# A change to a kernel

A Trainium2 kernel in raw Bass for eight cores. Each change is traced through the code before it is run; then its result is given, and at the end why.

## The inputs

From the reference program:

~~~python
D_MODEL = 1024
BATCH = 32
SEQ = 2048
DEPTH = 1
DEC_BATCH = 8
DEC_SEQ = 2048
PAST_LEN = 128
MLA_HEADS = 8
QK_NOPE = 128
QK_ROPE = 64
QK_HEAD = QK_NOPE + QK_ROPE
V_HEAD = 128
Q_LORA = 256
KV_LORA = 256
ROPE_THETA = 10000.0
Q_BLOCK = 128
CONV_DIM = 512
CONV_WIDTH = 31
D_FF = 4 * D_MODEL
EPS = 1e-6
IN_COLS = Q_LORA + KV_LORA + QK_ROPE + 2 * CONV_DIM + 2 * D_MODEL
SPLITS = [Q_LORA, Q_LORA + KV_LORA, Q_LORA + KV_LORA + QK_ROPE, Q_LORA + KV_LORA + QK_ROPE + 2 * CONV_DIM]
kernel_name = "gated_mla_conformer_encoder"
def setup_inputs(seed: int = 0) -> dict:
    key = jax.random.key(seed)
    ks = jax.random.split(key, 20)
    def w(k, shape, fan_in):
        return jax.random.normal(k, shape, jnp.float32) * (fan_in ** -0.5)
    def gain(k, shape):
        return 1.0 + 0.05 * jax.random.normal(k, shape, jnp.float32)
    def bias(k, shape):
        return 0.01 * jax.random.normal(k, shape, jnp.float32)
    L = DEPTH
    return {
        "x_prompt": jax.random.normal(ks[0], (BATCH, SEQ, D_MODEL), jnp.float32),
        "x_sample": jax.random.normal(ks[1], (DEC_BATCH, DEC_SEQ, D_MODEL), jnp.float32),
        "g_mix": gain(ks[2], (L, D_MODEL)),
        "w_in": w(ks[3], (L, D_MODEL, IN_COLS), D_MODEL),
        "g_q_lat": gain(ks[4], (L, Q_LORA)),
        "w_uq": w(ks[5], (L, Q_LORA, MLA_HEADS * QK_HEAD), Q_LORA),
        "g_kv_lat": gain(ks[6], (L, KV_LORA)),
        "w_ukv": w(ks[7], (L, KV_LORA, MLA_HEADS * (QK_NOPE + V_HEAD)), KV_LORA),
        "g_qk_q": gain(ks[8], (L, QK_HEAD)),
        "g_qk_k": gain(ks[9], (L, QK_HEAD)),
        "w_o_attn": w(ks[10], (L, MLA_HEADS * V_HEAD, D_MODEL), MLA_HEADS * V_HEAD),
        "w_dw": w(ks[11], (L, CONV_WIDTH, 1, CONV_DIM), CONV_WIDTH),
        "b_dw": bias(ks[12], (L, CONV_DIM)),
        "g_conv_ln": gain(ks[13], (L, CONV_DIM)),
        "b_conv_ln": bias(ks[14], (L, CONV_DIM)),
        "w_o_conv": w(ks[15], (L, CONV_DIM, D_MODEL), CONV_DIM),
        "w_out": w(ks[16], (L, D_MODEL, D_MODEL), D_MODEL),
        "g_ffn": gain(ks[17], (L, D_MODEL)),
        "w_ff1": w(ks[18], (L, D_MODEL, D_FF), D_MODEL),
        "w_ff2": w(ks[19], (L, D_FF, D_MODEL), D_FF),
    }
~~~

## The kernel

This version passes the check below. Parts that the changes do not touch are left out, as marked.

~~~python
import numpy as np
from contextlib import ExitStack
import concourse.bass as bass
import concourse.mybir as mybir
from concourse.bass_utils import run_bass_kernel_spmd
F32 = mybir.dt.float32
BF16 = mybir.dt.bfloat16
AF = mybir.ActivationFunctionType
ALU = mybir.AluOpType
D = 1024
H = 8
QKH = 192
# ... lines 13 to 19 left out
QB = 512
VS = 130
# ... lines 22 to 25 left out
class Op:
    __slots__ = ("eng", "fn", "waits", "sig", "sigval", "dma_key", "dma_val")
class Sched:
    ENGS = ("pe", "act", "dve", "pool", "sp")
    def __init__(self, nc, es, tag):
        self.nc = nc
        self.es = es
        self.tag = tag
        self.streams = {e: [] for e in self.ENGS}
        self.recs = {}
        self.dma_cnt = {}
        self.nops = 0
# ... lines 38 to 58 left out
    def _scan(self, reg, is_write, deps, eng=None):
        name, lo, hi, p0, p1 = reg
        rr = name == "psum"
        for r in self.recs.get(name, ()):
            if r[0] < hi and lo < r[1] and r[2] < p1 and p0 < r[3]:
                if is_write or r[5] or (rr and r[4].eng != eng):
                    kind = "raw" if (r[5] and not is_write) else "other"
                    prev = deps.get(r[4])
# ... lines 67 to 78 left out
    def add(self, eng, fn, reads=(), writes=(), dma_key=None):
# ... lines 80 to 94 left out
        for p, kind in deps.items():
            if p.dma_key is not None:
                waits.append(("dma", p.dma_key, 16 * self.dma_cnt[p.dma_key]))
# ... lines 98 to 107 left out
        if dma_key is not None:
            self.dma_cnt[dma_key] = self.dma_cnt.get(dma_key, 0) + 1
# ... lines 110 to 120 left out
        reads = [in_]
# ... lines 122 to 125 left out
        writes = [out] + ([accum] if accum is not None else [])
# ... lines 127 to 135 left out
        reads = [in0]
# ... lines 137 to 149 left out
        reads = [in0, in1]
# ... lines 151 to 154 left out
    def copy(self, eng, out, in_):
        if eng == "act":
            self.add("act", lambda e: e.activation(out=out, in_=in_, func=AF.Copy), reads=[in_], writes=[out])
        else:
            self.add(eng, lambda e: e.tensor_copy(out=out, in_=in_), reads=[in_], writes=[out])
    def memset(self, eng, out, val):
        self.add(eng, lambda e: e.memset(out, val), writes=[out])
    def dma(self, out, in_, key, reads=(), writes=(), slow=False, eng="sp"):
        kw = {"allow_slow_non_contiguous": True} if slow else {}
        self.add(eng, lambda e: e.dma_start(out=out, in_=in_, **kw), reads=reads, writes=writes, dma_key=key)
    def final_wait(self):
# ... lines 166 to 172 left out
        op.waits = [("dma", k, 16 * c) for k, c in self.dma_cnt.items()]
        self.streams["sp"].append(op)
    def emit(self):
# ... lines 176 to 187 left out
        def run(ename, eng):
            waited = {}
            for op in self.streams[ename]:
                for w in op.waits:
                    if w[0] == "dma":
# ... lines 193 to 196 left out
                    if val > waited.get(sid, 0):
# ... lines 198 to 206 left out
        with nc.Block() as block:
            @block.tensor
            def _(e):
                run("pe", e)
            @block.scalar
            def _(e):
                run("act", e)
            @block.vector
            def _(e):
                run("dve", e)
            @block.gpsimd
            def _(e):
                run("pool", e)
            @block.sync
            def _(e):
                run("sp", e)
class BufPool:
    def __init__(self, items):
        self.free = list(items)
    def get(self):
        assert self.free, "buffer pool exhausted (emission-order bug)"
        return self.free.pop(0)
    def put(self, x):
        self.free.append(x)
    def take(self, x):
# ... lines 232 to 234 left out
        raise AssertionError("requested buffer not free (emission-order bug)")
class WStream:
    def __init__(self, sch, ring, units):
        self.sch = sch
        self.ring = ring
        self.units = units
        self.R = ring.shape[1]
        self.freeslots = list(range(self.R))
        self.next_load = 0
        self.next_get = 0
        self.loaded = {}
    def pump(self):
        while self.freeslots and self.next_load < len(self.units):
            s = self.freeslots.pop(0)
            src, reg, ready = self.units[self.next_load]
            ready()
            n = src.shape[1]
            self.sch.dma(out=self.ring[:, s, 0:n], in_=src, key=("w", s), reads=[reg], writes=[self.ring[:, s, :]])
            self.loaded[self.next_load] = s
            self.next_load += 1
    def get(self):
        self.pump()
        i = self.next_get
        self.next_get += 1
        assert i in self.loaded, "weight ring too small for simultaneous units"
        s = self.loaded[i]
        return (i, self.ring[:, s, :])
    def done(self, h):
        s = self.loaded.pop(h[0])
        self.freeslots.append(s)
        self.pump()
UNITS = ([("Q1", 2048), ("A1", 2560), ("A20", 4096), ("A21", 4096), ("A3", 4096), ("UQ", 3072)]
         + [("M%d" % c, 3584) for c in range(8)] + [("O%d" % h, 4096) for h in range(2)]
         + [("F%d_%d" % (q, u), 4096) for q in range(2) for u in range(4)]
# ... lines 269 to 276 left out
class Flow:
    def __init__(self):
        self.T = 0.0
        self.heap = []
        self.flags = set()
        self.tick = None
# ... lines 283 to 288 left out
    def pop(self):
        assert self.heap, "nothing left to run (emission-order bug)"
# ... lines 291 to 294 left out
    def get(self, pool):
        while not pool.free:
            self.pop()
        return pool.get()
# ... lines 299 to 313 left out
    def merge(self, *streams):
        tot = [max(sum(c for c, _ in st), 1e-9) for st in streams]
# ... lines 316 to 331 left out
def build_program(nseq, S):
    NT = S // 128
    NB = S // QB
    NBLK = nseq * NB
    assert S % QB == 0
# ... lines 337 to 339 left out
    x_d = din("x", [nseq, S, D])
# ... lines 341 to 344 left out
    rope_d = din("rope", [128, 2, NT, 64])
    y_d = nc.dram_tensor("y", [nseq, S, D], F32, kind="ExternalOutput").ap()
    def scr(name, shape, dt=BF16):
        return nc.dram_tensor(name, list(shape), dt, kind="Internal").ap()
    sW = {n: scr("sW_" + n, [128, c]) for n, c in UNITS}
    sT = scr("sT", [2, 128, NT, 2, 64], F32)
    sK = [scr("sK%d" % p, [8, 128, S]) for p in range(2)]
    sV = [scr("sV%d" % p, [8, 128, NT * VS]) for p in range(2)]
    sU = [scr("sU%d" % p, [4, 128, S + 32]) for p in range(2)]
    sL = scr("sL", [NBLK, 128, 2 * QB])
    sX = scr("sX", [NBLK, 128, 8 * QB])
    def dreg(name, lo=0, hi=1):
        return ("dram_" + name, lo, hi, 0, 1)
    with ExitStack() as es:
# ... lines 359 to 361 left out
        SLOT = S + NT * VS + VS
        KTr = sb("KTr", [128, 2, S], BF16)
        kvr = sb("kvr", [128, 2, SLOT], BF16)
        rk = sb("rk", [128, 2, NT, 8], F32)
# ... lines 366 to 368 left out
        wuq = sb("wuq", [128, 3072], BF16)
        QTn = sb("QTn", [128, 8, QB], BF16)
        QTr = sb("QTr", [128, 8, QB], BF16)
# ... lines 372 to 380 left out
        W16 = sb("W16", [128, 4096 + 8 * 4 * VS], BF16)
# ... lines 382 to 405 left out
        Vst = W16[:, 4096:4096 + 8 * 4 * VS].rearrange("p (h t n) -> p h t n", h=8, n=VS)
# ... lines 407 to 409 left out
        prf = pring_v[:, :, :].rearrange("p a n -> p (a n)")
        tbq = prf[:, 0:1536]
        junkq = prf[:, 2048:2560]
        Kr = [kvr[:, p, 0:S] for p in range(2)]
        Vr = [kvr[:, p, S:S + NT * VS].rearrange("p (t n) -> p t n", n=VS) for p in range(2)]
        g_mix = cst[:, 0:8]
        g_ffn = cst[:, 8:16]
        g_ql = cst[:, 16:18]
        g_kvl = cst[:, 18:20]
        gqn = cst[:, 20:21]
        gkn = cst[:, 21:22]
        gln = cst[:, 22:26]
        bln = cst[:, 26:30]
        bdw = cst[:, 30:34]
        wdc = cst[:, 34:34 + 4 * CW].rearrange("p (i j) -> p i j", i=4)
        ss4 = st[:, 0:4]
        ssA4 = st[:, 8:12]
        ssQA = st[:, 16:24]
        sskpe = st[:, 24:28]
        ssk = st[:, 32:64].rearrange("p (t h) -> p t h", h=8)
        zk = st[:, 64:96].rearrange("p (t h) -> p t h", h=8)
        ssq = st[:, 96:128].rearrange("p (t h) -> p t h", h=8)
        rq = st[:, 160:192].rearrange("p (t h) -> p t h", h=8)
        lsum = st[:, 192:196]
        lssq = st[:, 196:200]
        lmean = st[:, 200:204]
        lmsq = st[:, 204:208]
        lvar = st[:, 208:212]
        rcp = st[:, 240:248].rearrange("p (a t) -> p a t", a=2)
        rs4 = st[:, 256:260]
        rsA4 = st[:, 264:268]
        rsQA = st[:, 272:280]
        lrs = st[:, 288:292]
        sch = Sched(nc, es, "m")
        pbank = [psum[:, i, :] for i in range(8)]
        pa = BufPool(pbank[0:5])
        pf = BufPool(pbank[5:8])
        pring = BufPool([pring_v[:, i, :] for i in range(8)])
        def wu(n):
            return (sW[n], dreg("W_" + n, 0, 4096), lambda: prep_upto(last_piece[n]))
        units = []
# ... lines 451 to 458 stand in the diff
            if i + NB < NBLK:
                units += uA[0:4]
            if i > 0:
                units += uF
            if i + NB < NBLK:
                units += uA[4:]
# ... lines 465 to 470 stand in the diff
        for name, c in UNITS:
            for c0 in range(0, c, 1024):
                pieces.append((name, c, c0, min(1024, c - c0)))
        NI, NO = len(stg_in), len(stg_out)
        prep_pos = [0]
        def prep_load(p):
# ... lines 477 to 489 stand in the diff
        def prep_upto(p):
            while prep_pos[0] - 2 < p and prep_pos[0] <= len(pieces):
                prep()
        def prep_all():
            prep_upto(len(pieces))
        def prep():
            p = prep_pos[0]
            prep_pos[0] += 1
            LK = NI - 1
            if p < len(pieces):
                if p == 0:
                    for k in range(LK):
                        prep_load(k)
                prep_cast(p)
            if 0 <= p - 1 < len(pieces):
                prep_store(p - 1)
            if p < len(pieces) and p + LK < len(pieces):
                prep_load(p + LK)
        sch.dma(out=xa[:, 0, :], in_=x_d[0, 0:128, :], key=("xa", 0), writes=[xa[:, 0, :]])
        sch.dma(out=xa[:, 1, :], in_=x_d[0, 128:256, :], key=("xa", 1), writes=[xa[:, 1, :]])
        sch.dma(out=cst[:], in_=gpk, key="cst", writes=[cst[:]])
        sch.memset("pool", mhalf[:], -0.5)
        sch.memset("pool", ident[:], 0.0)
        sch.add("pool", lambda e: e.affine_select(out=ident[:], in_=ident[:], compare_op=ALU.not_equal, fill=1.0,
                                                  base=0, pattern=[[-1, 128]], channel_multiplier=1),
                reads=[ident[:]], writes=[ident[:]])
        sch.memset("pool", identf[:], 0.0)
# ... lines 517 to 525 stand in the diff
            sch.dma(out=sU[p][:, :, 0:16].rearrange("i p n -> p i n"), in_=zv, key="uz",
                    reads=[krd[:]], writes=[dreg("U%d" % p, 0, 16)])
            sch.dma(out=sU[p][:, :, S + 16:S + 32].rearrange("i p n -> p i n"), in_=zv, key="uz",
                    reads=[krd[:]], writes=[dreg("U%d" % p, S + 16, S + 32)])
        sch.ts("dve", cst[:, 34:34 + 4 * CW], cst[:, 34:34 + 4 * CW], 0.5, ALU.mult)
        sch.ts("dve", cst[:, 22:30], cst[:, 22:30], 0.5, ALU.mult)
        tcs = gm[:, :, :].rearrange("p a n -> p (a n)")[:, 0:2 * NT * 64].rearrange("p (c t d) -> p c t d", c=2, d=64)
        tqk = x1buf[:, :, :].rearrange("p a n -> p (a n)")[:, 0:4 * NT * 64].rearrange("p (q t c d) -> p q t c d", q=2, c=2, d=64)
        gro = th[:, :, 0:64]
        sch.dma(out=tcs, in_=rope_d, key="tcs", writes=[gm[:]])
        for qi, gvec in enumerate((g_qk_q, g_qk_k)):
            sch.dma(out=gro[:, 2 * qi, :], in_=gvec[128:192].partition_broadcast(128), key="gro", writes=[th[:]])
            sch.dma(out=gro[:, 2 * qi + 1, 0:32], in_=gvec[160:192].partition_broadcast(128), key="gro", writes=[th[:]])
            sch.dma(out=gro[:, 2 * qi + 1, 32:64], in_=gvec[128:160].partition_broadcast(128), key="gro", writes=[th[:]])
        for qi in (1, 0):
            for cs in range(2):
                sch.tt("dve", tqk[:, qi, :, cs, :], tcs[:, cs, :, :],
                       gro[:, 2 * qi + cs:2 * qi + cs + 1, :].broadcast_to([128, NT, 64]), ALU.mult)
            sch.dma(out=sT[qi], in_=tqk[:, qi, :, :, :], key=("tqk", qi), reads=[x1buf[:]], writes=[dreg("T%d" % qi)])
        tbk = [latn[:, :, :].rearrange("p a n -> p (a n)"), latq[:, :, :].rearrange("p a n -> p (a n)")]
        M1 = 0.216
        T1 = 0.056
        fl = Flow()
        later = fl.later
        def gT(g, n):
            return g.rearrange("p (k o) -> p k o", o=1).broadcast_to([128, n, 128])
        def norm_chain(xin, ss, rs, t, dst, g, end=None):
            def a():
                sch.act(junk[:, :], xin, AF.Square, accum=ss[:, t:t + 1])
                later(1.5, b)
            def b():
                sch.rsqrt(rs[:, t:t + 1], ss[:, t:t + 1], 1.0 / D, EPS, mhalf[:, 0:1])
                later(1.3, c)
            def c():
                sch.ts("dve", xn[:, t % 2, :], xin, rs[:, t:t + 1], ALU.mult)
                later(1.3, d)
            def d():
                bT = fl.get(pf)
                bTb = bT.bitcast(BF16)
                for k in range(8):
                    sch.tr(bTb[:, k * 128:(k + 1) * 128], xn[:, t % 2, k * 128:(k + 1) * 128], ident[:])
                fl.T += 8 * T1
                later(0.2, lambda: e(bT, bTb))
            def e(bT, bTb):
                sch.tt("dve", dst[:, :, t * 128:(t + 1) * 128], bTb.rearrange("p (k n) -> p k n", n=128), gT(g, 8), ALU.mult)
                pf.put(bT)
                if end is not None:
                    end()
            a()
        def xa_load(j, t):
            if j == 0 and t < 2:
                return
            s, b = divmod(j, NB)
            r0 = b * QB + t * 128
            sch.dma(out=xa[:, t % 2, :], in_=x_d[s, r0:r0 + 128, :], key=("xa", t % 2), writes=[xa[:, t % 2, :]])
        def norm_A(j):
            out = []
            def first():
                xa_load(j, 0)
                xa_load(j, 1)
            for t in range(4):
                def end(t=t):
                    fl.flags.add(("nt", j, t))
                    if t < 2:
                        xa_load(j, t + 2)
                    if t == 3:
                        sch.dma(out=sX[j], in_=xTA[:, :, :].rearrange("p k n -> p (k n)"), key="sx",
                                reads=[xTA[:]], writes=[dreg("X%d" % j)])
                        fl.flags.add(("nA", j))
                def go(t=t, end=end):
                    if t >= 2:
                        fl.need(("nt", j, t - 2))
# ... lines 598 to 604 stand in the diff
            L = []
            z = {}
            def begin():
                fl.need(("nA", j))
                sch.dma(out=tabsK[:], in_=sT[1][:, b * 4:(b + 1) * 4, :, :], key="tabk", reads=[dreg("T1")], writes=[tabsK[:]])
                z["q"] = W.get()
                z["a"] = W.get()
                z["bky"] = fl.get(pf)
            L.append((0.0, begin))
            def lat1(t):
                bk = z[t] = fl.get(pf)
                w = z["q"][1]
                for k in range(8):
                    sch.mm(bk[:, 0:256], xTA[:, k, t * 128:(t + 1) * 128], w[:, k * 256:(k + 1) * 256], k == 0, k == 7)
            def lat2(t):
                bk = z[t]
                bky = z["bky"]
                w = z["a"][1]
                for k in range(8):
                    sch.mm(bk[:, 256:512], xTA[:, k, t * 128:(t + 1) * 128], w[:, k * 320:k * 320 + 256], k == 0, k == 7)
                for k in range(8):
                    sch.mm(bky[:, t * 64:(t + 1) * 64], xTA[:, k, t * 128:(t + 1) * 128], w[:, k * 320 + 256:(k + 1) * 320], k == 0, k == 7)
                if t == 3:
                    W.done(z["q"])
                    W.done(z["a"])
                later(5.2 * M1 + 0.2, lambda: lat3(t))
            def lat3(t):
                bk = z[t]
                sch.act(junk[:, 0:256], bk[:, 0:256], AF.Square, accum=ssQA[:, 2 * t:2 * t + 1])
                sch.act(junk[:, 256:512], bk[:, 256:512], AF.Square, accum=ssQA[:, 2 * t + 1:2 * t + 2])
                sch.act(junk[:, 512:576], z["bky"][:, t * 64:(t + 1) * 64], AF.Square, accum=sskpe[:, t:t + 1])
                later(1.2, lambda: lat4(t))
            def lat4(t):
                sch.rsqrt(rsQA[:, 2 * t:2 * t + 2], ssQA[:, 2 * t:2 * t + 2], 1.0 / KVL, EPS, mhalf[:, 0:2])
                later(1.3, lambda: lat5(t))
            def lat5(t):
                bk = z[t]
                sch.ts("dve", latq[:, t, :], bk[:, 0:256], rsQA[:, 2 * t:2 * t + 1], ALU.mult)
                sch.ts("dve", latn[:, t, :], bk[:, 256:512], rsQA[:, 2 * t + 1:2 * t + 2], ALU.mult)
                pf.put(bk)
# ... lines 645 to 647 left out
            for t in range(4):
                L.append((4 * M1, lambda t=t: lat1(t)))
                L.append((5.2 * M1, lambda t=t: lat2(t)))
# ... lines 651 to 663 left out
            def conv_g(p):
                if p % 2 == 0:
                    z["c"] = W.get()
                w = z["c"][1]
                bg = fl.get(pf)
# ... lines 669 to 675 left out
            def conv_a(p):
                w = z["c"][1]
                ba = fl.get(pf)
                for k in range(8):
                    o = ((p % 2 * 2) * 8 + k) * 128
                    sch.mm(ba[:, :], w[:, o:o + 128], xTA[:, k, :], k == 0, k == 7)
                if p % 2 == 1:
                    W.done(z["c"])
                def ev():
                    sch.stt(ust[:, p, :], gsb[:, p % 2, :], 1.0, ba[:, :], ALU.add, ALU.mult)
                    pf.put(ba)
                    sch.dma(out=sU[par][p, :, 16 + tok0:16 + tok0 + QB], in_=ust[:, p, :], key=("us", p),
                            reads=[ust[:, p, :]], writes=[("dram_U%d" % par, 16 + tok0, 16 + tok0 + QB, p, p + 1)])
                    if p == 3:
                        fl.flags.add(("A1", j))
                later(8 * M1 + 0.2, ev)
            def lat_T(t):
                fl.need(("krope", j))
                bT = fl.get(pf)
                bTb = bT.bitcast(BF16)
                sch.tr(bTb[:, 0:128], latn[:, t, 0:128], ident[:])
                sch.tr(bTb[:, 128:256], latn[:, t, 128:256], ident[:])
                sch.tr(bTb[:, 256:384], latq[:, t, 0:128], ident[:])
                sch.tr(bTb[:, 384:512], latq[:, t, 128:256], ident[:])
                sch.tr(bTb[:, 512:640], krd[:, t, :], ident[:])
                c = slice(t * 128, (t + 1) * 128)
                def ev():
                    sch.tt("dve", latT[:, :, c], bTb[:, 0:256].rearrange("p (c n) -> p c n", n=128), gT(g_kvl, 2), ALU.mult)
                    sch.tt("dve", qlst[:, :, c], bTb[:, 256:512].rearrange("p (c n) -> p c n", n=128), gT(g_ql, 2), ALU.mult)
                    sch.copy("act", KTr[:, par, tok0 + t * 128:tok0 + (t + 1) * 128], bTb[:, 512:640])
                    pf.put(bT)
                    if t == 3:
                        sch.dma(out=sL[j], in_=qlst[:, :, :].rearrange("p c n -> p (c n)"), key="ql",
                                reads=[qlst[:]], writes=[dreg("L%d" % j)])
                        fl.flags.add(("latT", j))
                later(5 * T1 + 0.2, ev)
            for p in range(4):
                L.append((8 * M1, lambda p=p: conv_g(p)))
                if p >= 2:
                    L.append((5 * T1, lambda p=p: lat_T(2 * (p - 2))))
                L.append((8 * M1, lambda p=p: conv_a(p)))
# ... lines 717 to 723 stand in the diff
            z = {}
            L = []
            def begin():
                fl.need(("latT", j))
                sch.memset("pool", Vst[:, :, :, 128:VS], 1.0)
                z["kv"] = W.get()
            L.append((0.0, begin))
            def kv_k(t, hf):
                w = z["kv"][1]
                bk = fl.get(pf)
                for c in range(2):
                    sch.mm(bk[:, :], latT[:, c, t * 128:(t + 1) * 128],
                           w[:, c * 2048 + hf * 512:c * 2048 + (hf + 1) * 512], c == 0, c == 1)
                def ev():
                    for h in range(4):
                        sch.act(junk[:, h * 128:(h + 1) * 128], bk[:, h * 128:(h + 1) * 128], AF.Square,
                                accum=ssk[:, t, hf * 4 + h:hf * 4 + h + 1])
                    sch.copy("dve", tbk[t % 2][:, hf * 512:(hf + 1) * 512], bk[:, :])
                    pf.put(bk)
                    if hf == 1:
                        fl.flags.add(("k", j, t))
                later(2 * M1 + 0.2, ev)
            def kv_v(t, hf):
                w = z["kv"][1]
                bk = fl.get(pf)
                for c in range(2):
                    sch.mm(bk[:, :], latT[:, c, t * 128:(t + 1) * 128],
                           w[:, c * 2048 + 1024 + hf * 512:c * 2048 + 1024 + (hf + 1) * 512], c == 0, c == 1)
                if t == 3 and hf == 1:
                    W.done(z["kv"])
                def ev():
                    sch.copy("act", Vst[:, hf * 4:(hf + 1) * 4, t, 0:128], bk.rearrange("p (h n) -> p h n", n=128))
                    pf.put(bk)
                    if t == 3 and hf == 1:
                        sch.dma(out=sV[par][:, :, b * 4 * VS:(b + 1) * 4 * VS].rearrange("h p n -> p h n"),
                                in_=Vst.rearrange("p h t n -> p h (t n)"), key="vs",
                                reads=[Vst], writes=[dreg("V%d" % par, b, b + 1)])
                        fl.flags.add(("V", j))
                later(2 * M1 + 0.2, ev)
            def kv_back(t):
                fl.need(("k", j, t))
                bT = fl.get(pf)
# ... lines 766 to 768 left out
                def ev():
# ... lines 770 to 773 left out
                    if t == 3:
                        sch.dma(out=sK[par][:, :, tok0:tok0 + QB].rearrange("h p n -> p h n"), in_=Kst, key="ks",
                                reads=[Kst], writes=[dreg("K%d" % par, b, b + 1)])
                        fl.flags.add(("K", j))
                later(8 * T1 + 0.2, ev)
            for t in range(4):
                L.append((2 * M1, lambda t=t: kv_k(t, 0)))
                L.append((2 * M1, lambda t=t: kv_v(t, 0)))
                L.append((2 * M1, lambda t=t: kv_k(t, 1)))
                L.append((2 * M1, lambda t=t: kv_v(t, 1)))
                if t > 0:
                    L.append((8 * T1, lambda t=t: kv_back(t - 1)))
            L.append((8 * T1, lambda: kv_back(3)))
            return L
        def load_xTc(j):
            sch.dma(out=xTc[:, :, :].rearrange("p k n -> p (k n)"), in_=sX[j], key="xtc",
                    reads=[dreg("X%d" % j)], writes=[xTc[:]])
        def load_x1(j):
            s, b = divmod(j, NB)
            for t in range(4):
                r0 = b * QB + t * 128
                sch.dma(out=x1buf[:, t, :], in_=x_d[s, r0:r0 + 128, :], key=("x1", t), writes=[x1buf[:, t, :]])
        def stage_C(j, nxtA, nxtC):
            s, b = divmod(j, NB)
            tok0 = b * QB
            L = []
            z = {}
            nA_first, nA = norm_A(nxtA) if nxtA is not None else (None, [])
            for c in range(8):
                def ga(c=c):
                    z["w"] = W.get()
# ... lines 805 to 811 left out
                    bk = fl.get(pf)
# ... lines 813 to 818 left out
                def ao():
                    fl.need(("attn", j))
                    w = z["w"][1]
                    bk = fl.get(pf)
# ... lines 823 to 828 left out
                def gc():
                    w = z["w"][1]
                    bk = fl.get(pf)
# ... lines 832 to 837 left out
                def co(c=c):
                    fl.need(("uact", j))
                    w = z["w"][1]
                    bk = fl.get(pf)
                    for k in range(4):
                        sch.mm(bk[:, :], w[:, (8 + k) * 128:(9 + k) * 128], uact[:, k, :], k == 0, k == 3)
                    W.done(z["w"])
                    def ev():
                        sch.stt(mtmp[:, 1, :], gsb[:, 1, :], 1.0, bk[:, :], ALU.add, ALU.mult)
                        pf.put(bk)
                        later(0.9, ev2)
                    def ev2():
                        sch.tt("pool", mT[:, c, :], mtmp[:, 0, :], mtmp[:, 1, :], ALU.add)
                        if c == 7:
                            fl.flags.add(("mT", j))
                    later(4 * M1 + 0.2, ev)
                L += [(8 * M1, ga), (8 * M1, gc), (8 * M1, ao), (4 * M1, co)]
                if c >= 3 and nA:
                    L.append(nA.pop(0))
            L += nA
            def outp(t, hf):
                if t == 0 and hf == 0:
                    fl.need(("mT", j))
                    z["o"] = [W.get(), W.get()]
                bk = fl.get(pf)
                w = z["o"][hf][1]
                for k in range(8):
                    sch.mm(bk[:, :], mT[:, k, t * 128:(t + 1) * 128], w[:, k * 512:(k + 1) * 512], k == 0, k == 7)
                if t == 3 and hf == 1:
                    W.done(z["o"][0])
                    W.done(z["o"][1])
                def ev():
                    v = x1buf[:, t, hf * 512:(hf + 1) * 512]
                    sch.stt(v, bk[:, :], 0.5, v, ALU.mult, ALU.add)
                    pf.put(bk)
                    if hf == 1:
                        later(0.9, ev2)
                def ev2():
                    def end():
                        if t == 3:
                            fl.flags.add(("n2", j))
                    norm_chain(x1buf[:, t, :], ss4, rs4, t, xTc, g_ffn, end)
                later(8 * M1 + 0.2, ev)
            for t in range(4):
# ... lines 882 to 888 stand in the diff
                if m == 0:
                    if q == 0 and u == 0:
                        fl.need(("n2", j))
                    z["f"] = W.get()
                w = z["f"][1]
                bk = fl.get(pf)
                for k in range(8):
                    sch.mm(bk[:, :], w[:, k * 512 + m * 128:k * 512 + (m + 1) * 128], xTc[:, k, :], k == 0, k == 7)
                if m == 3:
                    W.done(z["f"])
                    if q == 1 and u == 3 and nxtC is not None:
                        load_xTc(nxtC)
                def ev():
                    if m % 2 == 0:
                        sch.act(mtmp[:, (m // 2) % 2, :], bk[:, :], AF.Relu)
                        sch.act(hT[:, u * 4 + m, :], mtmp[:, (m // 2) % 2, :], AF.Square)
                    else:
                        sch.act(mtmp[:, (m // 2) % 2, :], bk[:, :], AF.Relu)
                        sch.tt("pool", hT[:, u * 4 + m, :], mtmp[:, (m // 2) % 2, :], mtmp[:, (m // 2) % 2, :], ALU.mult)
                    pf.put(bk)
                    fl.flags.add(("h", j, q, u * 4 + m))
                later(8 * M1 + 0.2, ev)
            def ff2(q, hf, t, kk2):
                if hf == 0 and t == 0:
                    for k in range(8):
                        fl.need(("h", j, q, kk2 * 8 + k))
                if t == 0 and kk2 == 0:
                    z["g"] = [W.get(), W.get()]
                if kk2 == 0:
                    z["b"] = fl.get(pf)
                bk = z["b"]
                w = z["g"][kk2][1]
                for kk in range(8):
                    k = kk2 * 8 + kk
                    sch.mm(bk[:, :], hT[:, k, t * 128:(t + 1) * 128], w[:, kk * 512:(kk + 1) * 512], k == 0, k == 15)
                if kk2 == 0:
                    return
                if t == 3:
                    W.done(z["g"][0])
                    W.done(z["g"][1])
                def ev():
# ... lines 930 to 932 left out
                    if q == 1 and hf == 1:
                        r0 = tok0 + t * 128
                        sch.dma(out=y_d[s, r0:r0 + 128, :], in_=x1buf[:, t, :], key=("y", t), reads=[x1buf[:, t, :]])
# ... lines 936 to 938 left out
            for q in range(2):
                for u in range(4):
                    for m in range(4):
                        L.append((8 * M1, lambda q=q, u=u, m=m: ff1(q, u, m)))
                for hf in range(2):
                    for t in range(4):
                        for kk2 in range(2):
                            L.append((8 * M1, lambda q=q, hf=hf, t=t, kk2=kk2: ff2(q, hf, t, kk2)))
            return L
        def load_kv(s, h, slot):
            par = s % 2
            if h == 0:
                for b in range(NB):
                    fl.need(("K", s * NB + b))
                    fl.need(("V", s * NB + b))
            sch.dma(out=Kr[slot], in_=sK[par][h], key=("kv", slot), reads=[dreg("K%d" % par, 0, NB)], writes=[Kr[slot]])
            sch.dma(out=kvr[:, slot, S:S + NT * VS], in_=sV[par][h], key=("kv", slot),
                    reads=[dreg("V%d" % par, 0, NB)], writes=[kvr[:, slot, S:S + NT * VS]])
        def load_B(i):
            s, b = divmod(i, NB)
# ... lines 959 to 961 left out
            if b + 1 < NB:
                fl.need(("A1", i + 1))
            sch.dma(out=tabsQ[:], in_=sT[0][:, b * 4:(b + 1) * 4, :, :], key="tabq", reads=[dreg("T0")], writes=[tabsQ[:]])
            sch.dma(out=qlb[:, :, :].rearrange("p c n -> p (c n)"), in_=sL[i], key="qlb", reads=[dreg("L%d" % i)], writes=[qlb[:]])
            sch.dma(out=uwin[:], in_=sU[par][:, :, tok0:tok0 + QB + 32].rearrange("i p n -> p i n"), key="uwin",
                    reads=[("dram_U%d" % par, tok0, tok0 + QB + 32, 0, 4)], writes=[uwin[:]])
        def stage_B(i):
            s, b = divmod(i, NB)
            par = s % 2
            L = []
# ... lines 972 to 975 left out
            L.append((0.0, lambda: load_kv(s, 0, 0)))
# ... lines 977 to 987 left out
            def q1(t):
# ... lines 989 to 991 left out
                for j in range(3):
                    for c in range(2):
                        sch.mm(bq[j][:, :], qlb[:, c, t * 128:(t + 1) * 128],
                               wuq[:, c * 1536 + j * 512:c * 1536 + (j + 1) * 512], c == 0, c == 1)
# ... lines 996 to 1000 left out
                def b_():
                    sch.rsqrt(rq[:, t, :], ssq[:, t, :], 1.0 / QKH, EPS, mhalf[:, 0:8])
                    later(2.1, c_)
                def c_():
# ... lines 1005 to 1029 left out
                def e_(bT, bTb):
                    sch.ts("dve", QTn[:, :, t * 128:(t + 1) * 128], bTb.rearrange("p (h n) -> p h n", n=128), gqn, ALU.mult)
# ... lines 1032 to 1041 left out
                def g_(bT2, bT2b):
                    v = bT2b[:, 0:512].rearrange("p (h n) -> p h n", n=128)
                    q4 = QTr[:, :, t * 128:(t + 1) * 128].rearrange("p (a r) n -> p a r n", r=2)
                    sch.copy("act", q4[0:64, :, 0, :], v[0:64, :, :])
                    sch.copy("act", q4[64:128, :, 1, :], v[64:128, :, :])
# ... lines 1047 to 1049 left out
            for t in range(4):
                if t > 0:
                    L.append((0.0, lambda t=t: fl.need(("qs", i, t - 1))))
                L.append((6 * M1, lambda t=t: q1(t)))
                for _ in range(4):
                    L.append((QGAP, lambda: None))
            steps = [(h, kt) for h in range(H) for kt in range(NT)]
# ... lines 1057 to 1059 left out
            def qk(k):
# ... lines 1061 to 1063 left out
                bs = fl.get(pa)
                sch.mm(bs[:, :], Kr[h % 2][:, kt * 128:(kt + 1) * 128], QTn[:, h, :], True, False)
                sch.mm(bs[:, :], KTr[:, par, kt * 128:(kt + 1) * 128], QTr[:, h, :], False, True)
                p = pring.get()
# ... lines 1068 to 1073 left out
            def pv(k):
                fl.need(("e", i, k))
                h, kt = steps[k]
                if kt == 0:
                    acc[h] = (fl.get(pa), fl.get(pa))
                p = pslots.pop(k)
                V = Vr[h % 2]
                for t in range(4):
                    o = acc[h][t // 2]
                    lhsT = p[:, t * 128:(t + 1) * 128]
                    if kt == 0 and t % 2 == 0:
                        v = V[:, kt, 0:129]
                        vz = bass.AP(v.tensor, v.offset, [list(v.ap[0]), [(NT - kt) * VS, 2], [1, 129]])
                        sch.mm(o.rearrange("p (t n) -> p t n", n=256)[:, :, 0:129], lhsT, vz, True, False)
                    else:
                        c0 = (t % 2) * 256
                        sch.mm(o[:, c0:c0 + 129], lhsT, V[:, kt, 0:129], False, kt == NT - 1 and t % 2 == 1)
                pring.put(p)
                if kt == NT - 1:
# ... lines 1093 to 1104 left out
            def head_T(h):
                if h >= 4 and i > 0:
                    fl.need(("mT", i - 1))
                bT = fl.get(pa)
# ... lines 1109 to 1112 left out
                def ev():
                    sch.copy("act", attnT[:, (8 * i + h) % 12, :], bTb[:, 0:512])
# ... lines 1115 to 1118 left out
            def ln(t):
# ... lines 1120 to 1122 left out
                def a():
                    bk = fl.get(pa)
# ... lines 1125 to 1128 left out
                def b_(bk):
                    sch.act(lnT[:, i2, :], bk[:, :], AF.Identity, accum=lsum[:, c1])
                    sch.act(lnT[:, i2, :], bk[:, :], AF.Square, accum=lssq[:, c1])
                    later(1.7, lambda: c_(bk))
                def c_(bk):
# ... lines 1134 to 1143 left out
                def e_():
                    bT = fl.get(pa)
# ... lines 1146 to 1154 left out
                        sch.act(th[:, k, :], bTb[:, k * 128:(k + 1) * 128], AF.Tanh, scale=gln[:, k:k + 1], bias=bln[:, k:k + 1])
                        sch.ts("dve", cacc[:, k, c], bTb[:, k * 128:(k + 1) * 128], gln[:, k:k + 1], ALU.mult, bln[:, k:k + 1], ALU.add)
                    pa.put(bT)
                    later(1.5, g_)
                def g_():
                    sch.stt(uact[:, :, c], th[:, :, :], 1.0, cacc[:, :, c], ALU.add, ALU.mult)
                    fl.flags.add(("ln", i, t))
                    if t == 3:
                        fl.flags.add(("uact", i))
                a()
            n = len(steps)
            ln_at = {}
            for t in range(4):
                ln_at.setdefault((H - 2) * NT + LA + 1 + t * (NT // 3), []).append(t)
            conv_end = (H - 2) * NT
            def step(k):
                if k < n:
                    qk(k)
                if k - LA >= 0:
                    pv(k - LA)
                conv_emit(-(-len(conv_ops) * (k + 1) // conv_end))
                if (k - LA) % NT == 1 and k - LA >= 0 and (k - LA) // NT + 1 < H:
                    h = (k - LA) // NT
                    load_kv(s, h + 1, (h + 1) % 2)
                for t in ln_at.get(k, ()):
                    if t == 0 and i == 0:
                        prep_all()
                    if t == 0 and i > 0:
                        fl.need(("mT", i - 1))
                    ln(t)
                if k == (H - 1) * NT and i + 1 < NBLK:
                    load_B(i + 1)
            for k in range(n + LA):
                c = (2 * M1 if k < n else 0) + (4 * 0.057 if k >= LA else 0)
                L.append((c, lambda k=k: step(k)))
            return L
        QGAP = 1.6
        pt = [0.0, 0.3]
        def tick():
            pt[0] += pt[1]
# ... lines 1195 to 1225 stand in the diff
            F = []
# ... lines 1227 to 1235 stand in the diff
                fl.tick = None
                load_xTc(0)
        fl.flush()
        sch.final_wait()
        sch.emit()
        nops = sch.nops
    return nc, nops
def rope_tables(S):
    inv_freq = (1.0 / (np.float32(10000.0) ** (np.arange(0, 64, 2, dtype=np.float32) / np.float32(64)))).astype(np.float32)
    pos = np.arange(S, dtype=np.float32)
    ang = pos[:, None] * inv_freq[None, :]
    ang = np.concatenate([ang, ang], axis=-1).astype(np.float32)
    cos = np.cos(ang).astype(np.float32)
    sin = np.sin(ang).astype(np.float32)
    sin_s = sin.copy()
    sin_s[:, 0:32] = -sin_s[:, 0:32]
    return cos, sin_s
def _tiles(a, c0, n):
    k = a.shape[0] // 128
    return a.reshape(k, 128, a.shape[1])[:, :, c0:c0 + n].transpose(1, 0, 2)
def pack_weights(w):
    wi, wff1, wff2 = w["w_in"], w["w_ff1"], w["w_ff2"]
    P = {}
    P["Q1"] = _tiles(wi, 0, 256)
    P["A1"] = _tiles(wi, 256, 320)
    for u in range(2):
        P["A2%d" % u] = np.concatenate([_tiles(wi, 576 + g * 512 + (u * 2 + j) * 128, 128)
                                        for j in range(2) for g in range(2)], axis=1)
    kv = w["w_ukv"].reshape(2, 128, 8, 2, 128)
    P["A3"] = kv.transpose(1, 0, 3, 2, 4)
    P["UQ"] = _tiles(w["w_uq"], 0, 1536)
    for c in range(8):
        P["M%d" % c] = np.concatenate([_tiles(w["w_o_attn"], c * 128, 128), _tiles(w["w_o_conv"], c * 128, 128),
                                       _tiles(wi, 1600 + c * 128, 128), _tiles(wi, 2624 + c * 128, 128)], axis=1)
    for h in range(2):
        P["O%d" % h] = _tiles(w["w_out"], h * 512, 512)
    for q in range(2):
        for u in range(4):
            P["F%d_%d" % (q, u)] = _tiles(wff1, (q * 4 + u) * 512, 512)
# ... lines 1275 to 1277 left out
    return np.concatenate([np.ascontiguousarray(P[n], dtype=np.float32).reshape(-1) for n, _ in UNITS])
# ... lines 1279 to 1287 left out
def kernel(**inputs):
    xp = np.asarray(inputs["x_prompt"], dtype=np.float32)
    xs = np.asarray(inputs["x_sample"], dtype=np.float32)
    S = xp.shape[1]
# ... lines 1292 to 1295 left out
    key = (nseq, S)
    if key not in _PROG:
        _PROG[key] = build_program(nseq, S)[0]
    nc = _PROG[key]
# ... lines 1300 to 1302 left out
    NT = S // 128
    cos, sin_s = rope_tables(S)
    rope = np.ascontiguousarray(np.stack([cos, sin_s]).reshape(2, NT, 128, 64).transpose(2, 0, 1, 3))
# ... lines 1306 to 1312 left out
~~~

## The check

Each version is built for the chip and then run in the instruction-level simulator with its race detector on. The run must end, and the outputs must be finite and agree with the reference within bounds. A version can fail by a data race, a semaphore race, a deadlock, NaN or inf, wrong values, a read of memory that it has not written, or a refusal by the build. The simulator fills memory that was never written with NaN and refuses most reads of bytes that still belong to an earlier tile. The race detector takes semaphore waits and drains, with what follows from them, as order. Queue order serves between TensorE's matmuls and transposes, except in the row-tile case below; on another engine it does not order a compute instruction's write after an earlier compute instruction's read, whatever the distance. It also counts as data races, when nothing orders them, two engines on one PSUM bank and 32-partition quadrant, reads included; two matmuls from different row tiles of one tiling mode into one bank and quadrant; and two Pool instructions in which different Q7 cores both read or both write the same 16 partitions, the cores being counted from each operand's start partition. A wait on an engine's compute instruction covers its earlier compute instructions. Most reads of SBUF or PSUM bytes last written under another tensor's name are refused, padding included.

## Change 1, to the kernel above

~~~diff
--- before.py
+++ after.py
@@ -451,8 +451,6 @@
         uA = [wu(n) for n in ("Q1", "A1", "A20", "A21", "A3")]
         uC = ([wu("M%d" % c) for c in range(8)] + [wu("O0"), wu("O1")])
         uF = ([wu("%s%d_%d" % (f, q, u)) for q in range(2) for f in "FG" for u in range(4)])
-        for j in range(min(NB, NBLK)):
-            units += uA
         for i in range(NBLK + 1):
             if i > 0:
                 units += uC
@@ -465,6 +463,9 @@
         W = WStream(sch, wring, units)
         stg_in = [x1buf[:, k, :] for k in range(4)] + [xTc[:, 4 * k:4 * k + 4, :].rearrange("p k n -> p (k n)").bitcast(F32)
                                                         for k in range(2)]
+        kvf = [kvr[:, k, :] for k in range(2)]
+        home = {"Q1": prf[:, 0:2048], "A1": kvf[0][:, 0:2560], "A20": QTn[:, :, :].rearrange("p h n -> p (h n)"),
+                "A21": QTr[:, :, :].rearrange("p h n -> p (h n)"), "A3": kvf[1][:, 0:4096], "UQ": wuq[:]}
         stg_out = ([uact[:, 2 * k:2 * k + 2, :].rearrange("p k n -> p (k n)") for k in range(2)]
                    + [attnT[:, 8 + 2 * k:10 + 2 * k, :].rearrange("p k n -> p (k n)") for k in range(2)])
         pieces = []
@@ -477,13 +478,21 @@
             name, c, c0, n = pieces[p]
             src = wpk[UOFF[name]:UOFF[name] + 128 * c].rearrange("(p n) -> p n", n=c)[:, c0:c0 + n]
             sch.dma(out=stg_in[p % NI][:, 0:n], in_=src, key=("pi", p % NI), writes=[stg_in[p % NI]])
+        def prep_out(p):
+            name, c, c0, n = pieces[p]
+            if name in home:
+                return home[name][:, c0:c0 + n]
+            return stg_out[p % NO][:, 0:n]
         def prep_cast(p):
             n = pieces[p][3]
-            sch.copy("act" if p % 2 else "dve", stg_out[p % NO][:, 0:n], stg_in[p % NI][:, 0:n])
+            sch.copy("act" if p % 2 else "dve", prep_out(p), stg_in[p % NI][:, 0:n])
         def prep_store(p):
             name, c, c0, n = pieces[p]
-            sch.dma(out=sW[name][:, c0:c0 + n], in_=stg_out[p % NO][:, 0:n], key=("po", p % NO),
-                    reads=[stg_out[p % NO]], writes=[dreg("W_" + name, c0, c0 + n)])
+            if name == "UQ":
+                return
+            v = prep_out(p)
+            sch.dma(out=sW[name][:, c0:c0 + n], in_=v, key=("po", p % NO) if name not in home else "ph",
+                    reads=[v], writes=[dreg("W_" + name, c0, c0 + n)])
         last_piece = {}
         for p, (name, c, c0, n) in enumerate(pieces):
             last_piece[name] = p
@@ -517,9 +526,6 @@
         sch.add("pool", lambda e: e.affine_select(out=identf[:], in_=identf[:], compare_op=ALU.not_equal, fill=1.0,
                                                   base=0, pattern=[[-1, 128]], channel_multiplier=1),
                 reads=[identf[:]], writes=[identf[:]])
-        for p in range(2):
-            sch.memset("dve", kvr[:, p, S + NT * VS:SLOT], 0.0)
-        sch.memset("dve", QTr[:], 0.0)
         sch.memset("dve", krd[:], 0.0)
         for p in range(2):
             zv = krd[:, 0, 0:64].rearrange("p (i n) -> p i n", i=4)
@@ -598,7 +604,7 @@
                     norm_chain(xa[:, t % 2, :], ssA4, rsA4, t, xTA, g_mix, end)
                 out.append((8 * T1, go))
             return first, out
-        def stage_A1(j):
+        def stage_A1(j, W):
             s, b = divmod(j, NB)
             par = s % 2
             tok0 = b * QB
@@ -717,7 +723,7 @@
                 if p >= 2:
                     L.append((5 * T1, lambda p=p: lat_T(2 * (p - 2) + 1)))
             return L
-        def stage_A2(j):
+        def stage_A2(j, W):
             s, b = divmod(j, NB)
             par = s % 2
             tok0 = b * QB
@@ -882,7 +888,7 @@
                 L.append((8 * M1, lambda t=t: outp(t, 0)))
                 L.append((8 * M1, lambda t=t: outp(t, 1)))
             if nxtA is not None:
-                L += stage_A1(nxtA)
+                L += stage_A1(nxtA, W)
             else:
                 L.append((20.0, None))
             def ff1(q, u, m):
@@ -1195,31 +1201,46 @@
             while pt[0] >= 1.0:
                 pt[0] -= 1.0
                 prep()
-        for _ in range(17):
+        for _ in range(5):
             prep()
         fl.tick = tick
-        W.pump()
+        class Fixed:
+            def __init__(self):
+                self.order = ["Q1", "A1", "A20", "A21", "A3"]
+                self.k = 0
+            def get(self):
+                n = self.order[self.k % 5]
+                self.k += 1
+                prep_upto(last_piece[n])
+                return (n, home[n])
+            def done(self, h):
+                pass
+        Wf = Fixed()
         f0, l0 = norm_A(0)
         f0()
         for c_, fn_ in l0:
             fl.run(c_, fn_)
             fl.flush()
         for j in range(NB):
-            for c_, fn_ in stage_A1(j):
+            for c_, fn_ in stage_A1(j, Wf):
                 fl.run(c_, fn_)
             nx = []
             if j + 1 < NBLK:
                 f0, nx = norm_A(j + 1)
                 fl.need(("A1", j))
                 f0()
-            A2 = stage_A2(j)
+            A2 = stage_A2(j, Wf)
             for k, (c_, fn_) in enumerate(A2):
                 fl.run(c_, fn_)
                 if nx and k % 5 == 4:
                     fl.run(*nx.pop(0))
             for c_, fn_ in nx:
                 fl.run(c_, fn_)
-        sch.dma(out=wuq[:], in_=sW["UQ"], key="wuq", reads=[dreg("W_UQ", 0, 4096)], writes=[wuq[:]])
+        prep_upto(last_piece["UQ"])
+        for k in range(2):
+            sch.memset("dve", kvr[:, k, S + NT * VS:SLOT], 0.0)
+        sch.memset("dve", QTr[:], 0.0)
+        W.pump()
         load_B(0)
         for i in range(NBLK + 1):
             nA = i + NB if i + NB < NBLK else None
@@ -1227,9 +1248,9 @@
             if i > 0:
                 F += stage_C(i - 1, nA, i if i < NBLK else None)
             elif nA is not None:
-                F += stage_A1(nA)
+                F += stage_A1(nA, W)
             if nA is not None:
-                F += stage_A2(nA)
+                F += stage_A2(nA, W)
             fl.merge(stage_B(i) if i < NBLK else [], F)
             if i == 0:
                 prep_all()
~~~

### Trace

1. Hunks in order.
 - `units` loses its first NB copies of `uA`.
 - `kvf` and `home` add weight homes in `prf`, `kvr`, `QTn`, `QTr`, `wuq`.
 - `prep_out`, `prep_cast` and `prep_store` send named pieces to the homes. UQ is not stored, and the others store under key `"ph"`.
 - The memsets of the `kvr` pad and `QTr` leave the start.
 - `stage_A1` and `stage_A2` take `W` as a parameter, and `stage_C` passes it.
 - The driver runs 5 preps instead of 17, drops the early `W.pump()`, and adds class `Fixed`, which is used for the NB prologue blocks.
 - The DMA into `wuq` is replaced by `prep_upto(last_piece["UQ"])`, the moved memsets and `W.pump()`. The main-loop calls get `W`.

2. Unit order. S=2048 gives NT=16 and NB=4; with 40 sequences over eight cores NBLK would be 20. `Fixed.order` is walked with k%5. In block 0, `begin` of A1 takes Q1 and A1, `conv_g(0)` takes A20, `conv_g(2)` takes A21, and `begin` of A2 takes A3. Blocks 1 to 3 repeat this, with 20 gets in all, and A1(j+1) is run only after all of A2(j).
 The ring then starts at i=0: units give `uA[0:4]`, then `uA[4:]`, and the driver runs `stage_A1(4, W)`, `stage_A2(4, W)`. At i=1 the units are uC, uA[0:4], uF, A3, while the code runs C's M and O gets, `stage_A1(nxtA, W)`, the ff gets, then A2. At i=16, nA is None and both sides omit uA. At i=20 uC and uF remain. The sequences agree on every trip.

3. Home sizes. `SLOT = S + NT * VS + VS` = 2048+2080+130 = 4258. A1 needs 2560 in `kvf[0]`, and A3 needs 4096 in `kvf[1]`; both fit. `QTn` and `QTr` hold 8*512 = 4096 each. `wuq` is 3072 wide, exactly UQ. Q1 takes 2048 columns of `prf`; `junkq` reaches column 2560, so they exist. All are bf16 like the old ring as far as printed; the dtype line of `pring_v` is left out. The views are 2-D with unit step, legal for ACT and DVE writes, DMA reads and TensorE operands. No SBUF is added.

4. Do stage A's own scratch writes hit a home? The layout lines 382 to 405 are left out. The printed users of `prf`, `QTn`, `QTr`, `wuq` and `kvr` are all in `stage_B` or `load_kv`. `fl.merge(stage_B(i) ..., F)` interleaves B with A1 and A2, so stage A scratch sharing bytes with `p` tiles, K, V or Q would already destroy live data in the passing version. Stage B starts only after the prologue, so the homes are not disturbed during their four uses.

5. Piece trips. Q1 has pieces 0–1, A1 2–4 (1024, 1024, 512), A20 5–8, A21 9–12, A3 13–16, UQ 17–19, and M0 starts at 20. Five preps leave `prep_pos` at 5: casts 0–4 and stores 0–3 are done. Get Q1: `prep_pos`-2<1 is false, and its data is cast. Get A1 has p=4: the tick has by then brought the position to 6, 4<4 is false, and cast 4 is present. Get A20 has p=8 and runs to position 10 unless the tick is ahead. A3 runs to 18. So each home is cast in emission order before its first matmul. A matmul slice of A1 such as k=3, columns 960 to 1216, crosses pieces 2 and 3, one cast by DVE and one by ACT; `_scan` matches every overlapping record, so both waits are found.

6. Staging. `prep_load(p+5)` writes slot (p-1)%6, whose cast came one prep earlier, and the overlap gives the wait. Non-home pieces still use `stg_out[p % NO]` with NO=4: piece 20 uses slot 0, and 24 waits for store 20. Ticks during the prologue may already handle M pieces, but these go to `uact` and `attnT[8:12]`, and i=0 writes only `attnT` 0–7; `prep_all()` precedes the first `ln`, which writes `uact`.

7. Could the shared key `"ph"` make a semaphore race? The Trainium skill's DMA page warns that two DMAs in flight on one semaphore can let a later one's increments fill the earlier one's count. There are 17 such stores. A wait below 16*17=272 could be exposed. Home pieces are each written once, and no DRAM reader of `W_Q1` etc. exists until `W.pump()`. The waiters are the `QTr` memset, the ring loads, `load_kv` writes and later `QTn`/`prf` writes, all emitted after A3's get. `16 * self.dma_cnt[p.dma_key]` is then 272, and no further `"ph"` DMA follows. Only all 17 completions meet that value. The key takes the place of `"wuq"`, so the number of semaphores does not rise.

8. Overwriting the homes. A21 in `QTr` is last read by `conv_a(3)` of block 3 on TensorE and by its stores. `sch.memset("dve", QTr[:], 0.0)` comes after the loops and is a write, so it picks up PE and DMA records. `load_kv(s, 0, 0)` writes `Kr[0]` over A1 afterwards, and slot 1 replaces A3 at head 1. `QTn` is overwritten by `e_` and Q1's columns by stage B, likewise later. An evacuation still queued in `fl` reads PSUM, not weights, so late pops cannot use a lost home.

9. Are zeros still in place before use? The zero halves of `QTr` need 0 before `g_` writes only `q4[0:64, :, 0, :]` and `q4[64:128, :, 1, :]`. The memset covers all 4096 columns before stage B, and A21's remnants go. For `vz` at kt=0, the second run starts NT*VS further on, which is the pad 4128..4257; the moved memset writes `S + NT * VS:SLOT`, and A3 stops at 4096. `load_kv` rewrites K and V fully before the reads.

10. UQ. `prep_store` returns for UQ, so `sW["UQ"]` is unwritten; its only reader was the removed DMA, and no `wu("UQ")` exists. `prep_upto(19)` makes sure that the position is at least 21, so casts 17–19 into `wuq[:, c0:c0+n]` are emitted. `q1` reads `wuq` on PE after them with recorded dependencies, and no later line writes it.

11. First `W.pump()`: it reads W_Q1 and the next units, stored by step 5; `ready()` calls `prep_upto` for each before the load is added. Every wait names something emitted earlier on its queues, so no cycle arises. `Fixed`'s methods close over `home`, `last_piece` and `prep_upto`, all defined before use. Python scoping of the new `W` parameter also holds in `stage_C`, which uses the outer stream.

12. Weighing: no fault was found. The riskiest new access is the overwrite of homes whose 17 stores share `"ph"`, closed by all those stores preceding every waiter and by the full-count wait `16 * self.dma_cnt[p.dma_key]`. The remaining doubt is the unseen layout of `pring_v` and the omitted scheduler lines. The forecast is that the check is passed.

Verdict before the run: it passes the check (chance of passing: 86 in 100).

### Result

The version passed the check.

## Why change 1 passed

A near version read memory that it had not written, or went out of bounds:

~~~text
RuntimeError: Attempt to read data for sbuf tensor QTr (id: 14) accessed memory that's uninitialized
~~~

From that version to this one:

~~~diff
--- before.py
+++ after.py
@@ -1212,4 +1212,5 @@
                 n = self.order[self.k % 5]
                 self.k += 1
+                prep_upto(last_piece[n])
                 return (n, home[n])
             def done(self, h):
~~~

The place where this could most easily have broken is the move from the ring to fixed homes. The ring's units carried `lambda: prep_upto(last_piece[n])`, and `pump` called `ready()` before each load. `Fixed.get` bypasses `pump`, so it must make that call itself.

Only five `prep()` calls precede the prologue. They cast pieces 0 to 4, which are Q1 and A1. Pieces 5 to 16 (A20, A21, A3) would otherwise depend on `tick`, which is paced by `pt[0] += pt[1]` and ignores what a stage needs.

The near version lacks only `prep_upto(last_piece[n])`, and its run stops on `QTr`, the home of A21 (pieces 9 to 12). The startup memset of `QTr` has also moved behind the prologue, so nothing else had filled those bytes. The reader is likely a `conv_g` or `conv_a` matmul of p=2 or 3, since the message names only the tensor.

With the line, A21's get drives `prep_pos` to at least 14. Casts 9 to 12 are then in the streams before the matmuls, and `_scan` can record the dependency. The deciding rule is the check's: memory never written may not be read by a matmul, as here. `_scan` can only depend on writes already emitted, as its printed code shows.

On a chip. No chip run of this version is shown, and a pass in the simulator leaves that open.

The trace in hindsight. Step 5 decided it: it walked `prep_upto` through the gets and showed each home cast before its first matmul. Its counts hold: positions 6, 10 and 18, and 17 home stores giving 272. Step 12 ranked the `"ph"` stores as the riskiest access, while the near version failed at the cast order that step 5 had closed.

Step 4 is false in "are all in `stage_B` or `load_kv`": the memsets of the `kvr` pad and of `QTr` stand in the driver, as steps 8 and 9 use them. They run after the prologue, so no harm follows.

Steps 3 and 4 rested on left-out layout lines. The pass settles, for the simulator, the doubts about the dtype of `pring_v` and about scratch overlapping a home.

To carry over. When weights stop going through a loader whose `ready()` forces their preparation, check that the replacement getter emits every preparing write before it hands out the buffer, above all where the buffer's startup memset has moved later.
